# A change to a kernel

A Trainium2 kernel in raw Bass. Each change is traced through the code before it is run; then its result is given, and at the end why.

## The inputs

From the reference program:

~~~python
D_MODEL = 1024
BATCH = 1
SEQ = 256
DEPTH = 2
HEAD_DIM = 64
GROUP_HEADS = 4
GROUP_WIDTH = GROUP_HEADS * HEAD_DIM
N_GROUPS = 4
MIX_WIDTH = N_GROUPS * GROUP_WIDTH
ROPE_THETA = 10000.0
EPS = 1e-6
Q_BLOCK = 128
NEG = -1e30
MLA_Q_RANK = 192
MLA_KV_RANK = 128
MLA_NOPE = 64
MLA_ROPE = 32
MLA_V = 64
MLA_QK = MLA_NOPE + MLA_ROPE
SWA_KV_HEADS = 2
WINDOW = 128
MOBA_BLOCK = 256
MOBA_TOPK = 3
D_FF = 2816
CONV_WIDTH = 3
PLE_DIM = 256
SB_COLS = 3 * GROUP_WIDTH
MLA_COLS = MLA_Q_RANK + MLA_KV_RANK + MLA_ROPE
SWA_COLS = GROUP_WIDTH + 2 * SWA_KV_HEADS * HEAD_DIM
MOBA_COLS = 3 * GROUP_WIDTH
OFF_SB = 0
OFF_MLA = OFF_SB + SB_COLS
OFF_SWA = OFF_MLA + MLA_COLS
OFF_MOBA = OFF_SWA + SWA_COLS
N_IN = OFF_MOBA + MOBA_COLS
kernel_name = 'hybrid_parallel_head_groups_block'
_drawn_inputs = setup_inputs
def setup_inputs(seed: int = 0) -> dict:
    key = jax.random.key(seed)
    ks = jax.random.split(key, 32)
    f32 = jnp.float32
    def nrm(k, shape, fan_in):
        return jax.random.normal(k, shape, f32) * (fan_in ** -0.5)
    def gain(k, shape):
        return 1.0 + 0.05 * jax.random.normal(k, shape, f32)
    L = DEPTH
    return {
        'x': jax.random.normal(ks[0], (BATCH, SEQ, D_MODEL), f32),
        'p': jax.random.normal(ks[1], (DEPTH, BATCH, SEQ, PLE_DIM), f32),
        'positions': jnp.tile(jnp.arange(SEQ, dtype=jnp.int32)[None, :], (BATCH, 1)),
        'attn_norm': gain(ks[2], (L, D_MODEL)),
        'w_in': nrm(ks[3], (L, D_MODEL, N_IN), D_MODEL),
        'mla_q_norm': gain(ks[4], (L, MLA_Q_RANK)),
        'mla_w_uq': nrm(ks[5], (L, MLA_Q_RANK, GROUP_HEADS * MLA_QK), MLA_Q_RANK),
        'mla_kv_norm': gain(ks[6], (L, MLA_KV_RANK)),
        'mla_w_ukv': nrm(ks[7], (L, MLA_KV_RANK, GROUP_HEADS * (MLA_NOPE + MLA_V)), MLA_KV_RANK),
        'mla_q_gain': gain(ks[8], (L, MLA_QK)),
        'mla_k_gain': gain(ks[9], (L, MLA_QK)),
        'swa_q_gain': gain(ks[10], (L, HEAD_DIM)),
        'swa_k_gain': gain(ks[11], (L, HEAD_DIM)),
        'swa_sinks': 0.5 * jax.random.normal(ks[12], (L, GROUP_HEADS), f32),
        'moba_q_gain': gain(ks[13], (L, HEAD_DIM)),
        'moba_k_gain': gain(ks[14], (L, HEAD_DIM)),
        'group_norm': gain(ks[15], (L, MIX_WIDTH)),
        'w_o': nrm(ks[16], (L, MIX_WIDTH, D_MODEL), MIX_WIDTH * 2 * DEPTH),
        'ffn_norm': gain(ks[17], (L, D_MODEL)),
        'w_up': nrm(ks[18], (L, D_MODEL, 2 * D_FF), D_MODEL),
        'conv_w': nrm(ks[19], (L, CONV_WIDTH, 2 * D_FF), CONV_WIDTH),
        'conv_b': 0.01 * jax.random.normal(ks[20], (L, 2 * D_FF), f32),
        'w_down': nrm(ks[21], (L, D_FF, D_MODEL), D_FF * 2 * DEPTH),
        'ple_proj': nrm(ks[22], (L, PLE_DIM, D_MODEL), PLE_DIM * 2 * DEPTH),
        'ple_gate': nrm(ks[23], (L, D_MODEL, D_MODEL), D_MODEL),
    }
def setup_inputs(seed=0):
    import zlib
    import numpy as np
    out = dict(_drawn_inputs(seed))
    spreads = {}
    factors = {'mla_q_norm': 4.667,
     'mla_q_gain': 4.278,
     'mla_k_gain': 4.526,
     'swa_q_gain': 4.066,
     'swa_k_gain': 4.485,
     'swa_sinks': 64.0,
     'moba_q_gain': 4.8,
     'moba_k_gain': 4.567,
     'conv_b': 8.0}
    for name, (base, spread) in spreads.items():
        noise = np.random.default_rng([zlib.crc32(name.encode()), seed]).standard_normal(out[name].shape)
        drawn = base * np.exp(spread * noise) if base else spread * noise
        out[name] = __import__('jax').numpy.asarray(drawn.astype(out[name].dtype))
    for name, factor in factors.items():
        out[name] = (out[name] * factor).astype(out[name].dtype)
    return out
~~~

## The kernel

This version passes the check below. Parts that the changes do not touch are left out, as marked.

~~~python
from contextlib import ExitStack
import numpy as np
import concourse.bass as bass
from concourse import mybir
F32 = mybir.dt.float32
F32R = mybir.dt.float32r
BF16 = mybir.dt.bfloat16
I32 = mybir.dt.int32
ALU = mybir.AluOpType
ACT = mybir.ActivationFunctionType
AX = mybir.AxisListType
P = 128
# ... lines 13 to 27 left out
FT = DFF // P
# ... lines 29 to 44 left out
DEEP = 6
# ... lines 46 to 54 left out
GATE_ROWS = [(0, 2), (2, 2), (4, 2), (6, 1), (7, 1)]
U_WO = len(WIN_PARTS)
U_PROJ = U_WO + len(WO_ROWS)
U_FFN = U_PROJ + 1
U_POOL = U_FFN + 2
STEPS = FT // 2
SEVEN = (4, 6, 8)
FEW = len(SEVEN)
DVE_FROM = 3
def eights(s):
    return s - sum(f < s for f in SEVEN)
def unit_up(s, half):
    return U_FFN + 2 * s + half
WHOLE = (M_MLA_A, M_MLA_B, U_PROJ)
HIGHS, LOWS = [0], [0]
for _u in range(U_POOL):
    HIGHS.append(HIGHS[-1] + (_u not in WHOLE and _u != M_SWA_B))
    LOWS.append(LOWS[-1] + (_u not in WHOLE and _u != U_WO))
U_DOWN = U_FFN + 2 * STEPS
U_GATE = U_DOWN + STEPS
UNITS = U_GATE + len(GATE_ROWS)
EARLY = 2
assert UNITS % DEEP == 0
MAGIC = 1.5 * 2.0 ** 23
TWO_PI = [6.28125, 0.0019353071693331003, 1.0253691153482577e-11]
SLOT = 2048
UP_AT = 32
COLS = ([n * w for _, w, _, n in WIN_PARTS] + [n * D for _, n in WO_ROWS]
        + [SLOT] * (U_GATE - U_PROJ) + [n * D for _, n in GATE_ROWS])
assert len(COLS) == UNITS and max(COLS) == SLOT
_at = [0]
def _cols(n):
    _at[0] += n
    return _at[0] - n
ST_X = _cols(8)
ST_L = _cols(8)
ST_PE = _cols(2)
ST_M = _cols(32)
ST_B = _cols(32)
ST_S = _cols(24)
RS_MLA, RS_MOBA, RS_SWA = _cols(8), _cols(8), _cols(8)
MX = _cols(8)
NB = _cols(8)
SNK = _cols(8)
DENS = [_cols(8) for _ in range(3)]
RDEN = _cols(8)
ST_G = _cols(16)
ST_ALL = _at[0]
GROUP_ORDER = [SB, MLA, MOBA, SWA]
PER_LAYER = {
    "x_squared": 8, "roots": 15, "mean_ready": 2, "up_first": 1, "hn_ready": 4, "xT_ready": 12, "hT_ready": 4, "roots_wide": 1, "row_root": 1,
    "xT_high": 12, "xT_low": 12, "pr_ready": 6, "squared": 7, "sums_ready": 4, "ssk_ready": 1,
    "lat_done": 2, "lat_T": 2, "cT_ready": 2, "mla_up": 2, "mla_up_ready": 4, "v_ready": 6,
    "mla_qk": 2, "mla_T": 2, "mT_ready": 4, "rrow_ready": 1, "up_high": 2, "up_low": 2, "cT_low": 2, "proj_high": 2, "proj_low": 2, "mla_high": 1, "mla_low": 1, "mla_a_high": 1, "mla_a_low": 1, "sbq_high": 1, "sbq_low": 1, "moba_qk": 1,
    "moba_T": 2, "mobaT_ready": 6, "swa_qk": 1, "swa_T": 2, "swaT_ready": 6, "sbT_ready": 3,
    "scores_ready": 9, "upper_rows": 3, "softmax_bias": 9, "sink_arg": 3,
    "sink_exp": 1, "probs_ready": 24, "probs_T": 9, "pt_ready": 7, "pv_ready": 4, "o_copied": 4, "o_T": 4, "pt_last": 2,
    "out_low": 1, "group_out": 3, "group_sq": 8, "group_done": 4, "sb_z": 3, "sb_abs": 3, "sb_exp": 3,
    "sb_log": 3, "sb_soft": 3, "sp_high": 3, "sp_low": 3, "sb_minus": 3, "sb_probs": 3, "groups_T": 4, "mix_ready": 4, "mix_low": 4,
# ... lines 114 to 120 stand in the diff
}
PAIRED = (0, 2, 1, 3)
GROUPED = (0, 1, 2, 3)
EVEN_ODD = ((slice(0, HD), slice(0, H, 2)), (slice(HD, P), slice(1, H, 2)))
LOW_HIGH = ((slice(0, HD), slice(0, 2)), (slice(HD, P), slice(2, H)))
PART_BANKS = (5, 4, 6)
PART_COLS = (slice(512, 1024), slice(0, 512), slice(1024, 1536))
PARTS = 3
AT_START, AT_MIDDLE, AT_GATE = (4, 5, 6, 7), (0, 1, 2, 3), (4, 5, 6, 7)
PROJ_BANKS = (4, 6, 5, 7)
def part_heads(order, part):
    if part == 1:
        return slice(0, H)
    heads = order[part:part + 2]
    return slice(H + heads[0], H + heads[1] + 1, heads[1] - heads[0])
def build(nc, x_in, p_cols, positions, w_in, w_uq, w_ukv, attn_cols, norm_gains,
          small_gains, w_o, w_up, conv_cols, w_down, ple_proj, ple_gate, out):
    with ExitStack() as ctx:
        def sb(name, shape, dt=F32):
            return ctx.enter_context(nc.sbuf_tensor(name, shape, dt))
        def sem(name):
            return ctx.enter_context(nc.semaphore(name))
        with nc.sbuf_tensor("raw", [P, DEEP, SLOT], F32) as raw:
            pass
        wl = sb("wl", [P, DEEP, SLOT], F32R)
        wh0 = sb("wh0", [P, SLOT + UP_AT], F32R)
        rope_c = sb("rope_c", [P, TT, HD])
        ident_b = sb("ident_b", [P, P], BF16)
        inv_freq = sb("inv_freq", [P, HD // 2])
        wh1 = sb("wh1", [P, SLOT + UP_AT], F32R)
        rope_s = sb("rope_s", [P, TT, HD])
        causal = sb("causal", [P, P], BF16)
        gcol = sb("gcol", [P, DEPTH, KT])
        neg_half = sb("neg_half", [P, 16])
        wh2 = sb("wh2", [P, SLOT + UP_AT], F32R)
        neg_tri = sb("neg_tri", [P, P])
        above = sb("above", [P, P], BF16)
        sb("wh_edge", [P, 32])
        wh = (wh0, wh1, wh2)
        x = sb("x", [P, TT, D])
        with nc.sbuf_tensor("proj_h", [P, SLOT], F32R) as proj_h:
            pass
        hT = sb("hT", [P, KT, SEQ])
        with nc.sbuf_tensor("quarters", [P, 2, 1536], F32) as quarters:
# ... lines 165 to 170 left out
        with nc.sbuf_tensor("g_plain", [P, 2 * STEPS, 512], F32) as g_plain:
# ... lines 172 to 174 left out
        with nc.sbuf_tensor("g_late", [P, 2, STEPS - EARLY, 2, SEQ], F32R) as g_late:
# ... lines 176 to 178 left out
        with nc.sbuf_tensor("mT_r", [P, 2 * H * SEQ], F32R) as mT_r:
# ... lines 180 to 187 left out
        with nc.sbuf_tensor("pT_l", [P, 2, SEQ], F32R) as pT_l:
# ... lines 189 to 191 left out
        with nc.sbuf_tensor("a_high", [P, 2, 7 * P], F32R) as a_high:
            pass
        ng = sb("ng", [P, 2 * D])
        with nc.sbuf_tensor("uq_l", [P, 2, H * QK], F32R) as uq_l:
            pass
        uq = sb("uq", [P, 2, H * QK])
        with nc.sbuf_tensor("ukv_l", [P, H * 2 * HD], F32R) as ukv_l:
# ... lines 199 to 205 left out
        with nc.sbuf_tensor("pb_r", [P, 1536], F32R) as pb_r:
            pass
        pb = sb("pb", [P, 1536])
        with nc.sbuf_tensor("pt_r", [P, 1536], F32R) as pt_r:
# ... lines 210 to 234 left out
        def w_high(u):
            a = UP_AT if U_FFN <= u < U_DOWN else 0
            return wh[u % RING][:, a:a + SLOT]
# ... lines 238 to 245 left out
        def g_flat(s, first):
            n = 2 * EARLY + s - EARLY
            return g_plain[:, n if first else n + STEPS - EARLY]
# ... lines 249 to 253 left out
                                 for a in range(2))
        def mixed(high, g):
            return (gT_h if high else gT_l)[:, 0] if g == GROUP_ORDER[0] else (
                hT_h if high else hT_l)[:, 2 * g:2 * g + 2, :]
        cv = [pb[:, 0:1024].rearrange("p (a n) -> p a n", a=4),
              pt[:, 0:1024].rearrange("p (a n) -> p a n", a=4)]
        low_halves = [a[:, H:H + 2, :] for a in (qk_sb, qk_moba)]
        tmp2 = tmp[:].rearrange("p (t n) -> p t n", t=TT)
        raw_landed = [sem(f"raw_landed{n}") for n in range(DEEP)]
        h_made = sem("h_made")
        l_made = sem("l_made")
        ffn_l_made = sem("ffn_l_made")
        w_used = sem("w_used")
        x_landed = [sem(f"x_landed{t}") for t in range(TT)]
        pos_landed = sem("pos_landed")
        gcol_landed = sem("gcol_landed")
        out_landed = sem("out_landed")
        consts_made = sem("consts_made")
        signs_made = sem("signs_made")
        rope_arg, rope_sin = sem("rope_arg"), sem("rope_sin")
        rope_done = sem("rope_done")
        dve_step, pool_step = sem("dve_step"), sem("pool_step")
        F = {name: sem(name) for name in PER_LAYER}
        block = ctx.enter_context(nc.Block())
        def load_small(eng, layer):
            eng.dma_start(sg[:, 0:S_ALL], small_gains[layer].partition_broadcast(P)
                          ).then_inc(F["sg_landed"], 16)
            eng.dma_start(uq[:, 0, :], w_uq[layer][0:P, :]).then_inc(F["uq_landed"], 16)
            for rows in (slice(0, QR - P), slice(QR - P, P)):
                eng.dma_start(uq[rows, 1, :], w_uq[layer][P:QR, :]).then_inc(F["uq2_landed"], 16)
            eng.dma_start(ukv[:], w_ukv[layer]).then_inc(F["ukv_landed"], 16)
        def before(layer):
            return {name: layer * count for name, count in PER_LAYER.items()}
        def quarter(i):
            t, half = divmod(i, 2)
            return t, slice(half * 512, (half + 1) * 512)
        def stat(a, n=1):
            return st[:, a:a + n]
        def per_head(ap, width):
            return ap.unsqueeze(2).broadcast_to([P, ap.shape[1], width])
        def unit_done(eng, layer, u):
            eng.wait_ge(w_used, layer * UNITS + u + 1 + RING)
        def highs(layer, u):
            n = len(WHOLE) + 1
# ... lines 298 to 306 stand in the diff
                sp.dma_start(x[:, t, :], x_in[0, t * P:(t + 1) * P, :]).then_inc(x_landed[t], 16)
            for layer in range(DEPTH):
                base = before(layer)
                def load(src, u):
                    slot, k = u % DEEP, src.shape[1]
                    if layer or u >= DEEP:
                        sp.wait_ge(w_used, layer * UNITS + u - DEEP + 1 + RING)
                    sp.dma_start(raw[:, slot, 0:COLS[u]].rearrange("p (k n) -> p k n", k=k),
                                 src).then_inc(raw_landed[slot], 16)
                def rows(w, k, n):
                    return w[layer][k * P:(k + n) * P, :].rearrange("(k p) n -> p k n", p=P)
                def load_up(s, half):
                    w = w_up[layer].rearrange("(k p) n -> p k n", p=P)
                    c = s * 256 + half * DFF
                    load(w[:, :, c:c + 256], unit_up(s, half))
                for u, (c, w, k, n) in enumerate(WIN_PARTS):
                    load(rows(w_in, k, n)[:, :, c:c + w], u)
                    if layer == 0 and u == M_SB_K:
                        load_small(sp, 0)
                for n, (k, m) in enumerate(WO_ROWS):
                    load(rows(w_o, k, m), U_WO + n)
                load(rows(ple_proj, 0, 2), U_PROJ)
                for s in range(STEPS):
                    for half in range(2):
                        load_up(s, half)
                    if s == 2 and layer + 1 < DEPTH:
                        load_small(sp, layer + 1)
                for s in range(STEPS):
                    load(rows(w_down, 2 * s, 2), U_DOWN + s)
                for n, (k, m) in enumerate(GATE_ROWS):
                    load(rows(ple_gate, k, m), U_GATE + n)
            for i in range(4):
                t, c = quarter(i)
                sp.wait_ge(F["x_done"], 4 * (DEPTH - 1) + i + 1)
                sp.dma_start(out[0, t * P:(t + 1) * P, c], x[:, t, c]).then_inc(out_landed, 16)
            sp.wait_ge(out_landed, 16 * 4)
        @block.gpsimd
        def _(pool):
            for t, v in ((neg_half, -0.5), (ident, 0.0), (causal, 0.0), (above, 0.0),
                         (neg_tri, -1.0), (neg_ones, -1.0)):
                pool.memset(t[:], v).then_inc(consts_made, 1)
            for j in range(HD // 2):
                freq = float(np.float32(ROPE_THETA ** (-2.0 * j / HD)))
# ... lines 350 to 370 left out
            for layer in range(DEPTH):
                base = before(layer)
                def low(u, done=ffn_l_made):
                    slot, n = u % DEEP, COLS[u]
                    pool.wait_ge(h_made, highs(layer, u))
                    pool.tensor_tensor(wl[:, slot, 0:n], raw[:, slot, 0:n],
                                       w_high(u)[:, 0:n].bitcast(F32), ALU.subtract
# ... lines 378 to 417 left out
                def rope_angles():
# ... lines 419 to 428 left out
                    for length in TWO_PI:
                        chained(ts(part, turns, length, None, ALU.mult))
                        chained(tt(angle, angle, part, ALU.subtract))
# ... lines 432 to 434 left out
                    chained(tt(part, tmp[:, 0:64], part, ALU.subtract))
# ... lines 436 to 443 left out
                        pool.tensor_copy(rope_c32[:, :, a * 16:(a + 1) * 16],
                                         rope_c[:, :, 0:32:2])
                        last = pool.tensor_copy(rope_s32[:, :, a * 16:(a + 1) * 16],
                                                rope_s[:, :, a * 32:(a + 1) * 32:2])
                    last.then_inc(rope_done, 1)
                if layer == 0:
                    rope_angles()
                def make_tables():
                    for i, c in enumerate((S_SWAQ, S_SWAK, S_MOBAQ, S_MOBAK)):
                        def gain(a, n):
                            return sg[:, a:a + n].unsqueeze(1).broadcast_to([P, TT, n])
                        for o, table, g in (
                                (gc[:, i], rope_c[:], gain(c, HD)),
                                (gs[:, i, :, 0:32], rope_s[:, :, 0:32], gain(c + 32, 32)),
                                (gs[:, i, :, 32:64], rope_s[:, :, 32:64], gain(c, 32))):
                            last = pool.tensor_tensor(o, table, g, ALU.mult)
                    last.then_inc(F["tables"], 1)
                pool.wait_ge(F["sums_ready"], base["sums_ready"] + 1)
                mean(ST_L, 2, QR)
                chained(mean(ST_L + 2, 2, KVR))
                inverse_root(ST_L, 4).then_inc(F["roots"], 1)
                if layer == 0:
                    rope_tables()
                pool.wait_ge(F["sums_ready"], base["sums_ready"] + 2)
                ssk = stat(ST_M + 8, 8).rearrange("p (t h) -> p t h", t=TT)
                chained(pool.tensor_tensor(ssk, ssk, stat(ST_PE, 2).unsqueeze(2)
                                           .broadcast_to([P, TT, H]), ALU.add))
                chained(mean(ST_M, 16, QK))
                pool.tensor_tensor(stat(ST_M + 24, 8), stat(ST_M + 8, 8), neg_half[:, 0:8],
                                   ALU.pow).then_inc(F["roots"], 1)
                chained(pool.tensor_tensor(stat(ST_M + 16, 8), stat(ST_M, 8), neg_half[:, 0:8],
                                           ALU.pow))
                query_scale(RS_MLA, stat(ST_M + 16, 8).rearrange("p (t h) -> p t h", t=TT), QK)
                if layer == 0:
                    pool.wait_ge(l_made, lows(layer, M_SWA_B))
                    pool.wait_ge(F["sg_landed"], base["sg_landed"] + 16)
                    pool.wait_ge(rope_done, 1)
                    make_tables()
                heads_root(ST_B, H, RS_MOBA, 3)
                low(U_WO, F["out_low"])
                heads_root(ST_S, 2, RS_SWA, 4, group=0)
                for n in range(1, 4):
                    group_root(n)
# ... lines 487 to 493 stand in the diff
                if layer + 1 < DEPTH:
                    pool.wait_ge(F["sg_landed"], 16 * (layer + 2))
                    make_tables()
        @block.scalar
        def _(act):
            act.dma_start(gcol[:], attn_cols).then_inc(gcol_landed, 16)
            def x_square(i):
                t, c = quarter(i)
                return act.activation(hn[:, t, c], x[:, t, c], ACT.Square, scale=D ** -0.5,
                                      accum_out=stat(ST_X + i))
            for layer in range(DEPTH):
                base = before(layer)
                def high(u, halves=None):
                    slot, n, c = u % DEEP, COLS[u], 0
                    act.wait_ge(raw_landed[slot],
                                (layer * (UNITS // DEEP) + u // DEEP + 1) * 16)
                    last = u - RING
                    while last in WHOLE:
                        last -= RING
                    act.wait_ge(w_used, layer * UNITS + last + 1 + RING)
                    if halves:
                        c = n // 2
                        act.activation(w_high(u)[:, 0:c], raw[:, slot, 0:c], ACT.Copy
                                       ).then_inc(F[halves], 1)
                    act.activation(w_high(u)[:, c:n], raw[:, slot, c:n], ACT.Copy
                                   ).then_inc(h_made, 1)
                def x_high(n, banks, quarters=range(4)):
                    for k in quarters:
                        t, half = divmod(k, 2)
                        c = slice(4 * half, 4 * half + 4), slice(t * P, (t + 1) * P)
                        if n == 0:
                            act.wait_ge(F["hT_ready"], base["hT_ready"] + k + 1)
                            src = hT[:, c[0], c[1]]
                        else:
                            act.wait_ge(F["xT_ready"], base["xT_ready"] + n + k + 1)
                            src = ps[:, banks[k], :].rearrange("p (k n) -> p k n", k=4)
                        act.activation((hU_h if n == 4 else hT_h)[:, c[0], c[1]], src, ACT.Copy
                                       ).then_inc(F["xT_high"], 1)
                def latent_high(a, unit, layer, name):
                    n = COLS[unit]
                    act.wait_ge(raw_landed[unit], (layer * (UNITS // DEEP) + 1) * 16)
                    act.activation(a[:, 0:n], raw[:, unit, 0:n], ACT.Copy).then_inc(F[name], 1)
                def copied(dst, src, ready, n, done, **kw):
# ... lines 537 to 724 left out
                act.wait_ge(raw_landed[U_PROJ % DEEP],
                            (layer * (UNITS // DEEP) + U_PROJ // DEEP + 1) * 16)
                act.activation(proj_h[:], raw[:, U_PROJ % DEEP, :], ACT.Copy
# ... lines 728 to 752 left out
                def low_half(s, half):
                    bank = 4 * (1 - s % 2) + 2 * half
                    unit_done(act, layer, unit_up(s, half))
# ... lines 756 to 773 left out
                def seven_high(i):
                    u = U_DOWN + SEVEN[i]
                    if i > 1:
                        unit_done(act, layer, U_DOWN + SEVEN[i - 2])
# ... lines 778 to 782 left out
                    if i == 1:
                        act.wait_ge(F["prod"], base["prod"] + STEPS - 1)
                        act.wait_ge(F["g_low"], base["g_low"] + eights(STEPS - 1))
# ... lines 786 to 790 left out
                for s in range(STEPS):
                    low_half(s, 0)
                    high(unit_up(s, 0) + 3)
# ... lines 794 to 797 left out
                    elif s > 1:
# ... lines 799 to 801 left out
                    high(unit_up(s, 1) + 3)
                    silu(s)
                    taps(s, 1)
                product_high(STEPS - 1)
                for s in range(DVE_FROM, STEPS):
                    if s in SEVEN:
                        act.wait_ge(F["w_sums"], base["w_sums"] + 4 * SEVEN.index(s) + 2)
                    high(U_DOWN + s)
                    if s in SEVEN:
                        seven_high(SEVEN.index(s))
                act.wait_ge(F["sevens_done"], base["sevens_done"] + 1)
                for o, bank in ((both_sums, 6), (minus_both, 5)):
                    act.activation(o, ps[:, bank, :], ACT.Copy).then_inc(F["sevens_copied"], 1)
                high(U_GATE)
                high(U_GATE + 1)
                x_high(8, AT_GATE)
                for n in range(2, len(GATE_ROWS)):
                    high(U_GATE + n)
                if layer + 1 < DEPTH:
                    act.wait_ge(F["g_low"], base["g_low"] + STEPS - FEW)
                    latent_high(pt_r, M_MLA_B, layer + 1, "mla_high")
                    latent_high(pb_r, M_MLA_A, layer + 1, "mla_a_high")
                for b in range(4):
                    t, c = quarter(b)
                    if b < 3:
                        act.wait_ge(F["gate_ready"], base["gate_ready"] + b + 1)
                    else:
                        unit_done(act, layer, UNITS - 1)
                    act.activation(hn[:, t, c], ps[:, b, :], ACT.Sigmoid
                                   ).then_inc(F["sigmoid"], 1)
                    if layer + 1 < DEPTH and b:
                        act.wait_ge(F["x_done"], base["x_done"] + b)
                        x_square(b - 1).then_inc(F["x_squared"], 1)
        @block.tensor
        def _(pe):
            pe.sem_inc(w_used, RING)
            pe.wait_ge(consts_made, 6)
            for _ in range(6):
                pe.matmul(ps[:, 7, 0:P], neg_ones[:], neg_ones[:], start=True, stop=True,
                          skip_group_check=True)
            pe.wait_ge(consts_made, 12)
            for layer in range(DEPTH):
                base = before(layer)
                def unit(u):
                    if u in WHOLE:
                        pe.wait_ge(raw_landed[u % DEEP],
                                   (layer * (UNITS // DEEP) + u // DEEP + 1) * 16)
                    elif u == U_WO:
# ... lines 850 to 855 stand in the diff
                    else:
                        pe.wait_ge(ffn_l_made, ffn_lows(layer, u))
                    return u % DEEP, w_high(u)
                def split_product(dst, a_h, a_l, b_h, b_l, start, stop):
                    pe.matmul(dst, a_h, b_h, start=start, stop=False, skip_group_check=True)
                    pe.matmul(dst, a_h, b_l, start=False, stop=False, skip_group_check=True)
                    return pe.matmul(dst, a_l, b_h, start=False, stop=stop,
                                     skip_group_check=True)
                def project_tile(u, t, banks, col, quarters=None, part=None):
                    (slot, high), (_, w, k0, n) = unit(u), WIN_PARTS[u]
                    if quarters is not None:
                        pe.wait_ge(F["hT_ready"], base["hT_ready"] + 2 * t + quarters + 1)
                    for i in part or range(n):
                        k, c, tok = k0 + i, slice(i * w, (i + 1) * w), slice(t * P, (t + 1) * P)
                        o = ps[:, banks[t], col:col + w]
                        if u in WHOLE:
                            mm = pe.matmul(o, hT[:, k, tok], raw[:, slot, c], start=k == 0,
                                           stop=k == KT - 1, skip_group_check=True)
                        else:
                            mm = split_product(o, hT_h[:, k, tok], hT_l[:, k, tok],
                                               high[:, c], wl[:, slot, c], k == 0,
                                               k == KT - 1)
                    if t == TT - 1 and i == n - 1:
                        mm.then_inc(w_used, 1)
                def project(u, banks, col):
                    for t in range(TT):
                        project_tile(u, t, banks, col)
                def project_T(u, bank, columns=range(2), blocks=range(KT), halves=False):
                    slot, high = (u % DEEP, w_high(u)) if halves else unit(u)
                    for j in columns:
                        for k in blocks:
                            c = slice(k * 256 + j * P, k * 256 + (j + 1) * P)
                            mm = split_product(ps[:, bank, j * 256:(j + 1) * 256],
                                               high[:, c], wl[:, slot, c], hT_h[:, k, :],
                                               hT_l[:, k, :], j == 0 and k == 0, k == KT - 1)
                    if j == 1 and k == KT - 1:
                        mm.then_inc(w_used, 1)
                def x_T(src, banks, ready, quarters=range(4)):
                    for k in quarters:
                        t, half = divmod(k, 2)
                        if ready:
                            pe.wait_ge(F[ready[0]], base[ready[0]] + ready[1] + k + 1)
                        elif layer:
# ... lines 899 to 906 left out
                def wide(u, n, k0, act_h, act_l, first, last, name=None):
                    slot, high = unit(u)
                    for b in range(4):
                        t, half = divmod(b, 2)
                        tok = slice(t * P, (t + 1) * P)
                        for k in range(n):
                            c = slice(k * D + half * 512, k * D + half * 512 + 512)
                            mm = split_product(ps[:, b, :],
                                               act_h[:, k0 + k, tok], act_l[:, k0 + k, tok],
                                               high[:, c], wl[:, slot, c],
# ... lines 917 to 1016 left out
                def latent_B(t, lows):
# ... lines 1018 to 1021 left out
                    for i in range(KT // 2):
# ... lines 1023 to 1027 left out
                        else:
                            pe.matmul(o, hT_h[:, k, tok], pt_r[:, c], start=False, stop=False,
                                      skip_group_check=True)
                            pe.matmul(o, hT_h[:, k, tok], wl[:, M_MLA_B, c], start=False,
# ... lines 1032 to 1087 left out
                pe.wait_ge(F["up_low"], base["up_low"] + 2)
# ... lines 1089 to 1186 left out
                def project_out(n, banks=range(4), blocks=None):
# ... lines 1188 to 1190 left out
                    for b in banks:
                        t, half = divmod(b, 2)
                        tok = slice(t * P, (t + 1) * P)
                        for k in blocks or range(m):
                            c = slice(k * D + half * 512, k * D + half * 512 + 512)
                            mm = split_product(ps[:, b, :], act_h[:, k0 % 2 + k, tok],
                                               act_l[:, k0 % 2 + k, tok], high[:, c],
                                               wl[:, slot, c], n == 0 and k == 0,
# ... lines 1199 to 1203 left out
                def project_last():
                    u = U_WO + len(WO_ROWS) - 1
                    (k0, m), g = WO_ROWS[-1], WO_ROWS[-1][0] // 2
                    slot, high = u % DEEP, w_high(u)
# ... lines 1208 to 1216 left out
                    pe.wait_ge(h_made, highs(layer, u))
# ... lines 1218 to 1220 left out
                    passes(mixed(True, g), wl[:, slot])
# ... lines 1222 to 1286 left out
                def project_p(n, blocks=range(2)):
                    slot, _ = unit(U_PROJ)
                    t, half = divmod(n, 2)
                    for k in blocks:
                        c = slice(k * D + half * 512, k * D + half * 512 + 512)
                        tok = slice(t * P, (t + 1) * P)
                        mm = split_product(ps[:, PROJ_BANKS[n], :], pT_h[:, k, tok],
                                           pT_l[:, k, tok], proj_h[:, c], wl[:, slot, c],
# ... lines 1295 to 1310 left out
                def up(s, half):
                    slot, high = unit(unit_up(s, half))
                    if half == 0 and s > 1:
                        pe.wait_ge(F["conv_done"], base["conv_done"] + (s - 1) * 4)
                    for j in range(2):
                        if s == 0:
                            n = PROJ_BANKS.index(4 + 2 * half + j)
# ... lines 1318 to 1322 left out
                        if s == 0 and half == 0 and j == 0:
                            pe.wait_ge(F["xT_low"], base["xT_low"] + 5)
                            for k, c in enumerate(cols):
# ... lines 1326 to 1329 left out
                                pe.matmul(o, wl[:, slot, c], hU_h[:, k, :], start=False,
# ... lines 1331 to 1337 left out
                        for k, c in enumerate(cols):
                            pe.matmul(both, high[:, c], hU_all[:, k].rearrange("p a n -> p (a n)"), start=k == 0,
                                      stop=False, skip_group_check=True)
                            mm = pe.matmul(o, wl[:, slot, c], hU_h[:, k, :], start=False,
                                           stop=k == KT - 1, skip_group_check=True)
                    mm.then_inc(w_used, 1)
                for s in range(STEPS):
                    for half in range(2):
                        up(s, half)
                pe.wait_ge(F["conv_done"], base["conv_done"] + 4 * (STEPS - 1))
                def down_seven(i):
                    s = SEVEN[i]
                    slot, high = unit(U_DOWN + s)
# ... lines 1351 to 1362 left out
                    if i == 0:
                        pe.wait_ge(F["conv_done"], base["conv_done"] + 4 * STEPS)
                    low = wl[:, slot]
# ... lines 1366 to 1373 left out
                    if i == FEW - 1:
                        mm.then_inc(F["sevens_done"], 1)
                    product(1, a22, high, low, 2).then_inc(w_used, 1)
                for s in range(STEPS):
                    if s in SEVEN:
                        down_seven(SEVEN.index(s))
                        continue
                    pe.wait_ge(F["g_low"], base["g_low"] + eights(s + 1))
                    wide(U_DOWN + s, 2, 0, g_high(s), g_low(s), s == 0, s == STEPS - 1,
                         name="down_done" if s == STEPS - 1 else None)
                x_T(x, AT_GATE, ("x_mlp", 0))
                slot, high = unit(U_GATE)
                for t in range(TT):
                    tok = slice(t * P, (t + 1) * P)
                    pe.wait_ge(F["xT_high"], base["xT_high"] + 8 + 2 * t + 1)
                    for half in range(2):
                        o = ps[:, 2 * t + half, :]
                        for k in range(GATE_ROWS[0][1]):
# ... lines 1392 to 1394 left out
                            pe.matmul(o, hT_h[:, k, tok], wl[:, slot, c], start=False,
# ... lines 1396 to 1404 left out
                wide(U_GATE + 1, GATE_ROWS[1][1], GATE_ROWS[1][0], hT_h, hT_l, False, False)
                def gate(n, t, half):
                    (k0, m), (slot, high), b = GATE_ROWS[n], unit(U_GATE + n), 2 * t + half
                    tok = slice(t * P, (t + 1) * P)
                    for k in range(m):
                        c = slice(k * D + half * 512, k * D + half * 512 + 512)
                        mm = split_product(ps[:, b, :], hT_h[:, k0 + k, tok],
                                           hT_l[:, k0 + k, tok], high[:, c],
                                           wl[:, slot, c], False, k0 + k == KT - 1)
# ... lines 1414 to 1429 left out
        def _(dve):
# ... lines 1431 to 1445 left out
            for layer in range(DEPTH):
# ... lines 1447 to 1460 left out
                def x_low(n, banks, quarters=range(4)):
                    for k in quarters:
# ... lines 1463 to 1468 left out
                        tt(l[o], src, h[o].bitcast(F32), ALU.subtract
                           ).then_inc(F["xT_low"], 1)
                def latent_low(o, a, unit, n, high, low):
                    dve.wait_ge(F[high], n)
                    c = slice(0, COLS[unit])
                    tt(o[:, c], raw[:, unit, c], a[:, c].bitcast(F32), ALU.subtract
# ... lines 1475 to 1499 left out
                def low(u, halves=False):
                    slot, n, c = u % DEEP, COLS[u], 0
                    if halves:
                        c = n // 2
                        dve.wait_ge(F["sbq_high"], base["sbq_high"] + 1)
                        tt(wl[:, slot, 0:c], raw[:, slot, 0:c], w_high(u)[:, 0:c].bitcast(F32),
                           ALU.subtract).then_inc(F["sbq_low"], 1)
                    dve.wait_ge(h_made, highs(layer, u))
                    tt(wl[:, slot, c:n], raw[:, slot, c:n], w_high(u)[:, c:n].bitcast(F32),
                       ALU.subtract).then_inc(l_made, 1)
                def split_unit(u):
                    slot, n = u % DEEP, COLS[u]
                    dve.wait_ge(raw_landed[slot],
                                (layer * (UNITS // DEEP) + u // DEEP + 1) * 16)
                    unit_done(dve, layer, u - RING)
                    high = w_high(u)[:, 0:n]
                    chained(dve.tensor_copy(high, raw[:, slot, 0:n]))
                    tt(wl[:, slot, 0:n], raw[:, slot, 0:n], high.bitcast(F32), ALU.subtract
                       ).then_inc(l_made, 1)
                def low_part(u, part):
                    slot, n = u % DEEP, COLS[u] // 2
                    c = slice(part * n, (part + 1) * n)
                    if part:
                        dve.wait_ge(h_made, highs(layer, u))
                    else:
                        dve.wait_ge(F["up_first"], base["up_first"] + 1)
                    last = tt(wl[:, slot, c], raw[:, slot, c], w_high(u)[:, c].bitcast(F32),
                              ALU.subtract)
                    if part:
                        last.then_inc(l_made, 1)
                def group_low(n):
                    g = GROUP_ORDER[n]
                    dve.wait_ge(F["mix_ready"], base["mix_ready"] + n + 1)
                    tt(mixed(False, g), ps[:, 7, :].rearrange("p (k n) -> p k n", k=2),
                       mixed(True, g).bitcast(F32), ALU.subtract).then_inc(F["mix_low"], 1)
# ... lines 1535 to 1549 left out
                def row_max(g, rs, order=PAIRED, sinks=None):
                    if g:
                        dve.wait_ge(F["probs_ready"], base["probs_ready"] + 8 * g)
                    for part in range(PARTS):
# ... lines 1554 to 1571 left out
                        tt(col(SNK), sink, col(MX), ALU.subtract).then_inc(F["sink_arg"], 1)
# ... lines 1573 to 1601 left out
                if layer == 0:
# ... lines 1603 to 1606 left out
                    latent_low(wl[:, M_MLA_B], pt_r, M_MLA_B, 1, "mla_high", "mla_low")
# ... lines 1608 to 1665 left out
                for o, w, h in ((uq_l, uq, uq_h), (ukv_l, ukv, ukv_h)):
                    tt(o[:], w[:], h[:].bitcast(F32), ALU.subtract).then_inc(F["up_low"], 1)
                for t in range(TT):
# ... lines 1669 to 1671 left out
                    tt(cT_l[:, 0:3:2, tok], src[:, 0:3:2], cT_h[:, 0:3:2, tok].bitcast(F32),
                       ALU.subtract)
                    o = cT_h[QR - P:P, 1, tok]
                    tt(o, src[QR - P:P, 1], o.bitcast(F32), ALU.subtract).then_inc(F["cT_low"], 1)
# ... lines 1676 to 1725 left out
                for b in range(3):
                    c = slice(b * 512, (b + 1) * 512)
                    dve.wait_ge(F["sp_high"], base["sp_high"] + b + 1)
                    tt(pt_r[:, c], sb_sp[:, c], sp_h[b].bitcast(F32), ALU.subtract
# ... lines 1730 to 1762 left out
                tt(wl[:, U_PROJ % DEEP, :], raw[:, U_PROJ % DEEP, :], proj_h[:].bitcast(F32),
                   ALU.subtract).then_inc(F["proj_low"], 1)
# ... lines 1765 to 1772 left out
                low(14)
                group_low(3)
                def add_to_x(name, unit, done, quarters=range(4)):
                    for b in quarters:
                        t, c = quarter(b)
                        if b < 3:
                            dve.wait_ge(F[name], base[name] + b + 1)
                        else:
                            unit_done(dve, layer, unit)
                        tt(x[:, t, c], x[:, t, c], ps[:, b, :], ALU.add).then_inc(F[done], 1)
                low_part(U_FFN, 0)
                add_to_x("wo_done", U_PROJ - 1, "x_mid", (0, 1))
                tt(pT_l[:], pT[:], pT_h[:].bitcast(F32), ALU.subtract).then_inc(F["proj_low"], 1)
                add_to_x("wo_done", U_PROJ - 1, "x_mid", (2,))
                x_mean(0)
                add_to_x("wo_done", U_PROJ - 1, "x_mid", (3,))
                norm(1)
                low_part(U_FFN, 1)
                x_low(4, AT_MIDDLE)
                low(U_FFN + 1)
                def summed(s, half):
                    bank = 4 * (1 - s % 2) + 2 * half
                    dve.wait_ge(F["low_copied"], base["low_copied"] + 2 * s + half + 1)
                    o = ps[:, bank:bank + 2, 0:SEQ]
                    tt(o, o, low_halves[half], ALU.add).then_inc(F["halves_summed"], 1)
                    dve.wait_ge(F["halves_summed"], base["halves_summed"] + 2 * s + half + 1)
                def taps(s, half):
                    par, bank = s % 2, 4 * (1 - s % 2) + 2 * half
                    for tap, name, before in ((1, "tap1", "tap2"), (0, "conv_done", "tap1")):
                        d = 2 - tap
                        for j in range(2):
                            i = 2 * half + j
                            f = s * 2 + half * FT + j
                            o = cv[par][:, i, d:SEQ]
                            dve.wait_ge(F[before], base[before] + s * 4 + i + 1)
                            stt(o, ps[:, bank + j, 0:SEQ - d], conv[:, tap, f:f + 1], o,
                                ALU.mult, ALU.add).then_inc(F[name], 1)
                def product(s):
                    g = cv[s % 2][:, 0:2, :]
                    dve.wait_ge(F["silu"], base["silu"] + s + 1)
                    dve.wait_ge(F["conv_done"], base["conv_done"] + s * 4 + 4)
                    o = g_flat(s, True).rearrange("p (k n) -> p k n", k=2) if s in SEVEN else g
                    tt(o, g, cv[s % 2][:, 2:4, :], ALU.mult).then_inc(F["prod"], 1)
                def product_low(s):
# ... lines 1817 to 1829 stand in the diff
                def weight_sums(i):
                    u = U_DOWN + SEVEN[i]
                    slot = u % DEEP
                    dve.wait_ge(raw_landed[slot],
                                (layer * (UNITS // DEEP) + u // DEEP + 1) * 16)
                    unit_done(dve, layer, U_DOWN + SEVEN[i - 2] if i > 1 else U_DOWN - 1)
                    b12, b11, b22, b21 = (raw[:, slot, n * 512:(n + 1) * 512] for n in range(4))
                    t2, t3, t4 = (quarters[:, i % 2, n * 512:(n + 1) * 512]
                                  for n in range(3))
                    tt(t3, b12, b22, ALU.add).then_inc(F["w_sums"], 1)
                    for n, (o, one, two) in enumerate(((b12, b12, b11), (t2, b12, b22),
                                                       (t4, t2, b21))):
                        tt(o, one, two, ALU.add).then_inc(F["w_sums"], 1)
                        if n < 2:
                            dve.wait_ge(F["w_sums"], base["w_sums"] + 4 * i + n + 2)
                def act_sums(i):
                    dve.wait_ge(F["prod"], base["prod"] + SEVEN[i] + 1)
                    a21, a11, a22, a12 = (g_flat(SEVEN[i], True)[:, n * P:(n + 1) * P]
                                          for n in range(4))
                    s1, s2, s3, s4 = (g_flat(SEVEN[i], False)[:, n * P:(n + 1) * P]
                                      for n in range(4))
                    chained(tt(s1, a21, a22, ALU.subtract))
                    tt(s3, a11, a21, ALU.subtract)
                    chained(tt(s2, s1, a11, ALU.subtract))
                    tt(s4, a12, s2, ALU.add).then_inc(F["a_sums"], 1)
                def act_rest(i):
                    dve.wait_ge(F["a_rounded"], base["a_rounded"] + i + 1)
                    rounded = a_high[:, i % 2].bitcast(F32)
                    s = SEVEN[i]
                    raw_a, sums_a = (g(s).rearrange("p k n -> p (k n)") for g in (g_high, g_low))
                    tt(raw_a[:, P:4 * P], g_flat(s, True)[:, P:4 * P], rounded[:, 0:3 * P],
                       ALU.subtract)
                    tt(sums_a, g_flat(s, False), rounded[:, 3 * P:7 * P], ALU.subtract
                       ).then_inc(F["a_rest"], 1)
                def weight_rest(i):
                    dve.wait_ge(F["w_rounded"], base["w_rounded"] + i + 1)
                    o = quarter_sums(i)
                    tt(o, quarters[:, i % 2], quarter_highs(i).bitcast(F32), ALU.subtract
                       ).then_inc(F["w_rest"], 1)
                def down_low(s):
                    u = U_DOWN + s
                    slot = u % DEEP
                    dve.wait_ge(h_made, highs(layer, u))
                    tt(wl[:, slot], raw[:, slot], w_high(u).bitcast(F32), ALU.subtract
                       ).then_inc(F["down_low"], 1)
                for s in range(DVE_FROM, STEPS):
                    if s in SEVEN:
                        weight_sums(SEVEN.index(s))
                        act_sums(SEVEN.index(s))
                    down_low(s)
                    if s in SEVEN:
                        act_rest(SEVEN.index(s))
                        weight_rest(SEVEN.index(s))
                dve.wait_ge(F["sevens_copied"], base["sevens_copied"] + 2)
                parts = [x[:, t, c] for t, c in map(quarter, range(4))]
                chained(tt(both_sums, both_sums, ps[:, 4, :], ALU.add))
                chained(tt(minus_both, minus_both, both_sums, ALU.subtract))
# ... lines 1887 to 1889 left out
                chained(tt(minus_both, minus_both, ps[:, 7, :], ALU.subtract))
                tt(parts[0], parts[0], minus_both, ALU.add).then_inc(F["sevens_added"], 1)
                chained(tt(parts[3], parts[3], ps[:, 4, :], ALU.add))
                add_to_x("down_done", U_GATE - 1, "x_mlp")
                x_low(8, AT_GATE)
                if layer + 1 < DEPTH:
                    latent_low(wl[:, M_MLA_B], pt_r, M_MLA_B, layer + 2, "mla_high", "mla_low")
# ... lines 1897 to 1935 left out
~~~

## The check

Each version is built for the chip and then run in the instruction-level simulator with its race detector on. The run must end, and the outputs must be finite and agree with the reference within bounds. A version can fail by a data race, a semaphore race, a deadlock, NaN or inf, wrong values, a read of memory that it has not written, or a refusal by the build. The simulator fills memory that was never written with NaN and refuses most reads of bytes that still belong to an earlier tile.

## Change 1, to the kernel above

~~~diff
--- before.py
+++ after.py
@@ -114,7 +114,7 @@
     "wo_done": 3, "x_mid": 4, "low_copied": 2 * STEPS, "halves_summed": 2 * STEPS, "tap2": 4 * STEPS, "tap1": 4 * STEPS, "conv_done": 4 * STEPS,
     "silu": STEPS, "prod": STEPS, "g_high": STEPS - FEW, "g_low": STEPS - FEW,
     "w_sums": 4 * FEW, "a_sums": FEW, "a_rounded": FEW, "a_rest": FEW, "w_rounded": FEW, "w_rest": FEW,
-    "down_low": STEPS - DVE_FROM, "sevens_done": 1, "sevens_copied": 2, "sevens_added": 1,
+    "down_low": STEPS - DVE_FROM, "up_low": 2 * STEPS - 3, "sevens_done": 1, "sevens_copied": 2, "sevens_added": 1,
     "proj_done": 3, "pp_ready": 4, "down_done": 3, "x_mlp": 4, "gate_ready": 3, "sigmoid": 4, "ple_term": 4,
     "x_done": 4, "tables": 1, "sg_landed": 16, "uq_landed": 16, "uq2_landed": 32,
     "ukv_landed": 16, "conv_landed": 16, "p_landed": 16, "ng_landed": 16,
@@ -298,9 +298,11 @@
             return layer * (UNITS - n) + (u + 1 - n if u >= U_FFN else HIGHS[u + 1])
         def lows(layer, u):
             return layer * LOWS[U_POOL] + LOWS[u + 1]
+        BY_VECTOR = [unit_up(s, n) for s in range(1, STEPS) for n in range(2)][1:]
+        POOL_UNITS = [u for u in (*range(U_POOL, U_DOWN + DVE_FROM), *range(U_GATE, UNITS))
+                      if u not in BY_VECTOR]
         def ffn_lows(layer, u):
-            n = STEPS - DVE_FROM
-            return layer * (UNITS - U_POOL - n) + (u + 1 - U_POOL - (n if u >= U_GATE else 0))
+            return layer * len(POOL_UNITS) + POOL_UNITS.index(u) + 1
         @block.sync
         def _(sp):
             for t in range(TT):
@@ -487,7 +489,7 @@
                 for t in range(TT):
                     x_root(1, t)
                 pool.wait_ge(F["hn_ready"], base["hn_ready"] + 4)
-                for u in (*range(U_POOL, U_DOWN + DVE_FROM), *range(U_GATE, UNITS)):
+                for u in POOL_UNITS:
                     if u == U_GATE:
                         pool.wait_ge(F["sevens_added"], base["sevens_added"] + 1)
                     low(u)
@@ -850,6 +852,8 @@
                         pe.wait_ge(F["out_low"], layer + 1)
                     elif u < U_POOL:
                         pe.wait_ge(l_made, lows(layer, u))
+                    elif u in BY_VECTOR:
+                        pe.wait_ge(F["up_low"], base["up_low"] + BY_VECTOR.index(u) + 1)
                     elif U_DOWN + DVE_FROM <= u < U_GATE:
                         pe.wait_ge(F["down_low"],
                                    base["down_low"] + u + 1 - U_DOWN - DVE_FROM)
@@ -1817,13 +1821,22 @@
                     dve.wait_ge(F["g_high"], base["g_high"] + eights(s + 1))
                     tt(g_low(s), cv[s % 2][:, 0:2, :], g_high(s).bitcast(F32), ALU.subtract
                        ).then_inc(F["g_low"], 1)
+                def up_low(u):
+                    slot = u % DEEP
+                    dve.wait_ge(h_made, highs(layer, u))
+                    tt(wl[:, slot], raw[:, slot], w_high(u).bitcast(F32), ALU.subtract
+                       ).then_inc(F["up_low"], 1)
                 dve.wait_ge(F["conv_landed"], base["conv_landed"] + 16)
                 for s in range(STEPS):
                     summed(s, 0)
+                    if s + 1 < STEPS:
+                        up_low(unit_up(s + 1, 1))
                     if s and s - 1 not in SEVEN:
                         product_low(s - 1)
                     taps(s, 0)
                     summed(s, 1)
+                    if s + 2 < STEPS:
+                        up_low(unit_up(s + 2, 0))
                     taps(s, 1)
                     product(s)
                 product_low(STEPS - 1)
~~~

### Trace

1. The diff, hunk by hunk.
- `PER_LAYER`: an entry `"up_low": 2 * STEPS - 3` goes into the `"down_low"` line. It touches semaphore creation and every `base["up_low"]`.
- `BY_VECTOR` and `POOL_UNITS` are new lists; `ffn_lows` now counts by position in `POOL_UNITS` (semaphore `ffn_l_made`).
- The gpsimd loop runs over `POOL_UNITS`, so it does fewer `low(u)` calls.
- `unit(u)` on the tensor engine gets a branch waiting on `F["up_low"]` for units in `BY_VECTOR`, ahead of reads of `wl[:, slot]` and `w_high(u)`.
- The vector engine gets `up_low(u)`, which reads `raw` and `w_high(u)`, writes `wl[:, slot]` and increments `F["up_low"]`; it is called twice per FFN step.

2. Sizes. `FT = DFF // P` is 2816/128 = 22, so `STEPS = FT // 2` = 11. The comprehension gives 2 × 10 = 20 units for s = 1..10, and `[1:]` drops `unit_up(1, 0)`, leaving 19. The constant `2 * STEPS - 3` is also 19. As `UNITS` = U_FFN + 22 + 11 + 5 and `UNITS % DEEP == 0`, U_FFN is 4 modulo 6.

3. Pool side. `U_POOL = U_FFN + 2` is `unit_up(1, 0)`, the dropped unit, so `POOL_UNITS` is that unit, down units 0, 1, 2 and five gate units: 9. The increments of `ffn_l_made` come from `low(u)` in the same order. `ffn_lows(0, U_POOL)` = 1, `ffn_lows(0, U_DOWN)` = 2, the last gate 9, and layer 1 begins at 10. These agree with one increment per unit, and `unit` never calls `ffn_lows` for a vector unit because the earlier branch takes it. This count closes.

4. Does every vector unit get its low part once? Iteration s calls `up_low(unit_up(s + 1, 1))` when s ≤ 9 and `up_low(unit_up(s + 2, 0))` when s ≤ 8. s = 0 yields (1,1) and (2,0); s = 4 yields (5,1) and (6,0); s = 9 yields (10,1) alone. That is 10 + 9 = 19 calls, in the order of `BY_VECTOR`. Production is complete and ordered.

5. Can a new vector wait hang? `up_low(unit_up(s + 1, 1))` waits `h_made` for `unit_up(s, 0) + 3`, which is the same unit. The scalar engine issues `high(unit_up(s, 0) + 3)` right after `low_half(s, 0)`, which `summed(s, 0)` already needs. For the second call, `high(unit_up(s, 1) + 3)` is `unit_up(s + 2, 0)`, issued after `low_half(s, 1)`. Neither needs a later vector result in the printed lines. The operands are SBUF tiles of the same form as `down_low`'s, with two inputs and an fp32r output, legal for the vector engine. No hang shows here.

6. Is the name `up_low` free? The original `PER_LAYER` already has `"up_low": 2`, beside `"up_high": 2`. A Python dict literal with a repeated key keeps one entry, with the last value. So `F = {name: sem(name) for name in PER_LAYER}` makes one semaphore, and `before` gives `layer * 19`. The build raises nothing for this.

7. Who else increments it? The vector engine's latent code has `for o, w, h in ((uq_l, uq, uq_h), (ukv_l, ukv, ukv_h))` with `.then_inc(F["up_low"], 1)`: 2 per layer. The tensor engine has `pe.wait_ge(F["up_low"], base["up_low"] + 2)`. The real total is therefore 2 + 19 = 21 per layer, against a base step of 19.

8. Layer 0, first vector unit. `unit_up(1, 1)` = U_FFN + 3, slot 1 (4 + 3 = 7 modulo 6). `unit` waits `up_low >= 0 + 0 + 1`. The count is already 2, since the tensor engine itself waited for 2 in the MLA part. The wait passes without `up_low(unit_up(1, 1))` having run. Its write `tt(wl[:, slot], ...)` raises the count to 3, two above what the reader asks.

9. Does some other wait order that read? `up(1, 1)` has half 1, so the printed `conv_done` wait is not taken. Before it, `up(1, 0)` waits on `ffn_l_made`, from gpsimd, for `unit_up(1, 0)`; that low needs `h_made` through the same unit, an earlier high than (1,1)'s. It says nothing of vector's (1,1) write or of the scalar copy into `w_high(unit_up(1, 1))`. The `s == 0` lines do not apply to `up(1, 1)`. The reads of `high[:, c]` and `wl[:, slot, c]` in its matmuls therefore have no ordering with either write. The Trainium skill's architecture page says engines run in parallel and meet only through semaphores, so nothing else supplies an order.

10. A middle trip. `unit_up(5, 0)` has index 7 and waits 8, while its own increment makes the count 10. For half 0, the wait `conv_done >= (s - 1) * 4` = 16 needs the taps of step 3, and vector issued `up_low(unit_up(5, 0))` before `taps(3, 1)`, so that half has a likely cover. `unit_up(5, 1)` has index 8 and waits 9, which is reached by the write of (4,1), while its own write gives 11. Half 1 is uncovered in the printed lines at each s. The last, (10,1), waits 19 and completes at 21.

11. Layer 1. `base["up_low"]` = 19 and the count is 21 on entry. The wait `base + 2` = 21 is met before the new `uq_l` and `ukv_l` are written, so that guard loses its meaning too.

12. Which kind of fault is met? All increments come from one engine in a fixed order, so the thresholds are merely too low; that is less like a semaphore race. The matmuls read SBUF slots that vector and scalar write with no order between them, in layer 0 at `up(1, 1)`, on every schedule. Stale weights would also give wrong values, but the unordered access comes first. The forecast is a data race on `wl` slot 1 or its high part.

Verdict before the run: it fails with a data race (chance of passing: 2 in 100).

### Result

The version failed with a data race.

~~~text
RaceCondition: Single-core race (core 0)
READ(wh1) without proper synchronization with prior op WRITE(wh1) which is Activation instruction #148, but this READ is only synchronized with Activation instructions through #146.
Prior Instruction I-861 : ACT Activation wait:S[w_used]>=20 out=[dt.float32r@wh1_set+32:[[2080, 128], [1, 2048]]] in=[dt.float32@raw_set+2048:[[12288, 128], [1, 2048]], 0, 1, 0] func=ActivationFunctionType.Copy  update:S[h_made]++1
Current Instruction I-2703 :  PE Matmult wait:S[up_low]>=1 out=[dt.float32@ps_set+1024:[[4096, 128], [1, 512]]] in=[dt.float32r@hT_hl_set+32:[[4128, 128], [1, 512]], dt.float32r@wh1_set+32:[[2080, 128], [1, 128]]] start_tensor_calc=True stop_tensor_calc=False tile_size=(128, 128) tile_position=(0, 0) 
~~~

## Trying a fix

Steps 6 to 8 already found it: instruction I-2703 waits `S[up_low]>=1`, met by the latent increments, so its read of `wh1` follows Activation only through #146, not write #148 (I-861). The new FFN count needs its own semaphore; restoring the old count of 2 also mends step 11.

~~~diff
--- before.py
+++ after.py
@@ -115,5 +115,5 @@
     "silu": STEPS, "prod": STEPS, "g_high": STEPS - FEW, "g_low": STEPS - FEW,
     "w_sums": 4 * FEW, "a_sums": FEW, "a_rounded": FEW, "a_rest": FEW, "w_rounded": FEW, "w_rest": FEW,
-    "down_low": STEPS - DVE_FROM, "up_low": 2 * STEPS - 3, "sevens_done": 1, "sevens_copied": 2, "sevens_added": 1,
+    "down_low": STEPS - DVE_FROM, "ffn_up_low": 2 * STEPS - 3, "sevens_done": 1, "sevens_copied": 2, "sevens_added": 1,
     "proj_done": 3, "pp_ready": 4, "down_done": 3, "x_mlp": 4, "gate_ready": 3, "sigmoid": 4, "ple_term": 4,
     "x_done": 4, "tables": 1, "sg_landed": 16, "uq_landed": 16, "uq2_landed": 32,
@@ -854,5 +854,5 @@
                         pe.wait_ge(l_made, lows(layer, u))
                     elif u in BY_VECTOR:
-                        pe.wait_ge(F["up_low"], base["up_low"] + BY_VECTOR.index(u) + 1)
+                        pe.wait_ge(F["ffn_up_low"], base["ffn_up_low"] + BY_VECTOR.index(u) + 1)
                     elif U_DOWN + DVE_FROM <= u < U_GATE:
                         pe.wait_ge(F["down_low"],
@@ -1826,5 +1826,5 @@
                     dve.wait_ge(h_made, highs(layer, u))
                     tt(wl[:, slot], raw[:, slot], w_high(u).bitcast(F32), ALU.subtract
-                       ).then_inc(F["up_low"], 1)
+                       ).then_inc(F["ffn_up_low"], 1)
                 dve.wait_ge(F["conv_landed"], base["conv_landed"] + 16)
                 for s in range(STEPS):
~~~

With `ffn_up_low` separate, the 19 calls per layer match 19 waits in `BY_VECTOR` order and a base step of 19. Each matmul follows its own `up_low(u)`, which follows `h_made`, so both parts are ordered; `up_low` returns to 2 per layer. One more semaphore is taken. The remaining risk is a left-out line that relied on gpsimd's former waits or on `ffn_l_made`; a pass is likely. Chance of passing: 88 in 100.

The patched version passed the check.

The pass confirms that a separate counter lets the vector engine make the 19 low parts with each read ordered; the patched version was not run on a chip. The patch cures the fault and adds no wait. It keeps the whole change and costs one more semaphore. The three edits ran together, so none is proven alone, and the forecast's risk from left-out lines did not show in the run.

## Why change 1 failed

The rule comes from the code: a wait for at least a count proves that a certain write is done only when increments made before that write cannot fill that count. Before the change, `unit` waited for these units on `ffn_l_made`, which gpsimd raised in `low(u)` after waiting on `h_made`; that ordered both parts.

A chip is exposed too: the Trainium skill's architecture page calls unsynchronised concurrent access to the same memory a real hazard, and an early matmul could read old weights.

The trace in hindsight. The deciding steps, 6 to 8, hold. Recounted: 19 vector units, 9 pool units, 21 increments per layer against a base step of 19, and in layer 0 for (5,1) a wait of 9 against its own 11.

Step 9 had to rest partly on lines of `up` that are left out; the message settles the doubt, showing no order with the scalar copy. Step 12 left open `wl` slot 1 or the high part; the message names `wh1`. Step 11's miscount, the MLA guard of layer 1 already met at 21, was not reported by any run; the patched version lacks it, because its base step is again 2.

To carry over. When a change adds a counted semaphore to a name-keyed table, search the table and every `then_inc` for that name: a repeated key merges two counters silently, and earlier increments can satisfy the new waits.
